# A change to a kernel

A Trainium2 kernel in Tile. Each change is traced through the code before it is run; then its result is given, and at the end why.

## The inputs

From the reference program:

~~~python
D_MODEL = 1024
BATCH = 1
SEQ = 2048
DEPTH = 2
CHUNK = 64
N_MIXERS = 2
CONV_WIDTH = 4
EPS = 1e-6
D_RNN = D_MODEL
LRU_BLOCKS = 8
LRU_BLOCK_W = D_RNN // LRU_BLOCKS
RG_C = 8.0
GDN_HEAD_DIM = 128
GDN_HEADS = max(4, D_MODEL // GDN_HEAD_DIM)
GDN_DK = GDN_HEAD_DIM
GDN_DV = GDN_HEAD_DIM
GDN_HK = GDN_HEADS * GDN_DK
GDN_HV = GDN_HEADS * GDN_DV
GDN_PROJ = 2 * GDN_HK + 2 * GDN_HV + 2 * GDN_HEADS
kernel_name = "hybrid_rglru_gdn_adaln_trunk"
_drawn_inputs = setup_inputs
def setup_inputs(seed: int = 0) -> dict:
    key = jax.random.key(seed)
    ks = jax.random.split(key, 24)
    n_a = (DEPTH + 1) // 2
    n_b = DEPTH // 2
    f32 = jnp.float32
    nrm = lambda k, shp, sc: jax.random.normal(k, shp, f32) * sc
    x = jax.random.normal(ks[0], (BATCH, SEQ, D_MODEL), f32)
    c = jax.random.normal(ks[1], (BATCH, D_MODEL), f32)
    ada_w = nrm(ks[2], (DEPTH, D_MODEL, 3 * D_MODEL), 0.5 * D_MODEL ** -0.5)
    ada_b = nrm(ks[3], (DEPTH, 3 * D_MODEL), 0.02)
    norm_g = 1.0 + nrm(ks[4], (DEPTH, D_MODEL), 0.02)
    final_g = 1.0 + nrm(ks[5], (D_MODEL,), 0.02)
    lru_in_w = nrm(ks[6], (n_a, D_MODEL, 2 * D_RNN), D_MODEL ** -0.5)
    lru_conv_w = nrm(ks[7], (n_a, CONV_WIDTH, D_RNN), CONV_WIDTH ** -0.5)
    lru_conv_b = nrm(ks[8], (n_a, D_RNN), 0.01)
    lru_gate_w = nrm(ks[9], (n_a, 2, LRU_BLOCKS, LRU_BLOCK_W, LRU_BLOCK_W), LRU_BLOCK_W ** -0.5)
    lru_gate_b = nrm(ks[10], (n_a, 2, D_RNN), 0.01)
    a_target = jax.random.uniform(ks[11], (n_a, D_RNN), f32, 0.9, 0.999)
    s_lam = a_target ** (1.0 / RG_C)
    lru_lambda = jnp.log(s_lam) - jnp.log1p(-s_lam)
    lru_out_w = nrm(ks[12], (n_a, D_RNN, D_MODEL), D_RNN ** -0.5)
    gdn_in_w = nrm(ks[13], (n_b, D_MODEL, GDN_PROJ), D_MODEL ** -0.5)
    gdn_conv_w = nrm(ks[14], (n_b, CONV_WIDTH, 2 * GDN_HK + GDN_HV), CONV_WIDTH ** -0.5)
    gdn_a_log = jnp.log(jax.random.uniform(ks[15], (n_b, GDN_HEADS), f32, 1.0, 16.0))
    dt = jnp.exp(jax.random.uniform(ks[16], (n_b, GDN_HEADS), f32, math.log(1e-3), math.log(1e-1)))
    gdn_dt_bias = dt + jnp.log(-jnp.expm1(-dt))
    gdn_onorm_g = 1.0 + nrm(ks[17], (n_b, GDN_DV), 0.02)
    gdn_out_w = nrm(ks[18], (n_b, GDN_HV, D_MODEL), GDN_HV ** -0.5)
    return {"x": x, "c": c, "ada_w": ada_w, "ada_b": ada_b, "norm_g": norm_g, "final_g": final_g,
            "lru_in_w": lru_in_w, "lru_conv_w": lru_conv_w, "lru_conv_b": lru_conv_b,
            "lru_gate_w": lru_gate_w, "lru_gate_b": lru_gate_b, "lru_lambda": lru_lambda,
            "lru_out_w": lru_out_w,
            "gdn_in_w": gdn_in_w, "gdn_conv_w": gdn_conv_w, "gdn_a_log": gdn_a_log,
            "gdn_dt_bias": gdn_dt_bias, "gdn_onorm_g": gdn_onorm_g, "gdn_out_w": gdn_out_w}
def setup_inputs(seed=0):
    import zlib
    import numpy as np
    out = dict(_drawn_inputs(seed))
    spreads = {}
    factors = {'norm_g': 5.979,
     'final_g': 2.689,
     'lru_conv_b': 5.013,
     'lru_gate_b': 22.152,
     'gdn_a_log': 4.158,
     'gdn_onorm_g': 30.142}
    for name, (base, spread) in spreads.items():
        noise = np.random.default_rng([zlib.crc32(name.encode()), seed]).standard_normal(out[name].shape)
        drawn = base * np.exp(spread * noise) if base else spread * noise
        out[name] = jnp.asarray(drawn.astype(out[name].dtype))
    for name, factor in factors.items():
        out[name] = (out[name] * factor).astype(out[name].dtype)
    return out
~~~

## The kernel

This version passes the check below. Parts that the changes do not touch are left out, as marked.

~~~python
from contextlib import ExitStack
import concourse.bass as bass
import concourse.tile as tile
from concourse import mybir
from concourse._compat import with_exitstack
from concourse.masks import make_identity
F32 = mybir.dt.float32
F32R = mybir.dt.float32r
BF16 = mybir.dt.bfloat16
AF = mybir.ActivationFunctionType
ALU = mybir.AluOpType
S = 2048
D = 1024
P = 128
KT = D // P
T = 1024
NU = S // T
TC = 512
NTC = T // TC
TB = TC // P
NB = T // P
NH = 8
ZS = ((1, 1, 1, 1, 1, 0, 0, 3), (1, 1, 1, 1, 1, 0, 0, 3))
AHEAD = 8
POOLED = ""
KINDS = "kvq"
TP = 5
TURN = 2
BLK = 2
KTN, QTN = 6, 5
EPS = 1e-6
# ... lines 32 to 35 left out
    def __init__(self, n):
        self.n, self.taken, self.freed = n, 0, {}
class Hold:
    def __init__(self, weave, slots, token, n):
        self.weave, self.slots, self.token, self.n = weave, slots, token, n
    def done(self):
        self.n -= 1
        if self.n == 0:
            self.weave.put(self.slots, self.token)
class Thread:
    def __init__(self, gen, prio, t):
        self.gen, self.prio, self.t, self.want = gen, prio, t, None
class Weave:
    SEEN = 0.92
    LAG = {"pe": 0.2, "act": 0.3, "dve": 0.3, "pool": 0.2}
    def __init__(self):
        self.free = dict.fromkeys(("pe", "act", "dve", "pool", "sp", "dma"), 0.0)
        self.threads = []
        self.now = 0.0
    def spawn(self, gen, prio, delay=0.0):
        th = Thread(gen, prio, self.now + delay)
        self.threads.append(th)
        self.advance(th, None)
    def advance(self, th, value):
        self.now = th.t
        try:
            th.want = th.gen.send(value)
        except StopIteration:
            self.threads.remove(th)
    def put(self, slots, token):
        slots.freed[token] = self.now
    def set(self, event, value=True):
        event.t, event.value = self.now, value
    def start(self, th):
        w = th.want
        if isinstance(w, Event):
            return None if w.t is None else max(th.t, w.t)
        if isinstance(w, Slots):
            last = w.taken - w.n
            if last < 0:
                return th.t
            return max(th.t, w.freed[last]) if last in w.freed else None
        return max(th.t, self.free.get(w[0], 0.0))
# ... lines 79 to 104 left out
def trunk_kernel(ctx, tc, x, c, ada_w, ada_b, ada_c, norm_c, final_g, w1, cw1, cb1, gate_w, gate_b, lam, ow1,
                 w2, wab, cw2, a_log, dt_bias, onorm, ow2, out):
    nc = tc.nc
    act, dve, pool, pe, sp = nc.scalar, nc.vector, nc.gpsimd, nc.tensor, nc.sync
    PSUM = bass.MemoryType.PSUM
    dram = ctx.enter_context(tc.tile_pool(name="dram", bufs=1, space=bass.MemoryType.DRAM))
    cp = ctx.enter_context(tc.tile_pool(name="cp", bufs=1))
    hp = ctx.enter_context(tc.tile_pool(name="hp", bufs=1))
    xp = ctx.enter_context(tc.tile_pool(name="xp", bufs=2))
    ps = ctx.enter_context(tc.tile_pool(name="ps", bufs=2, space=PSUM))
    pools = {}
    y_d = dram.tile([D, S], F32, name="y_d")
    x1_d = dram.tile([S, D], F32, name="x1_d")
    z_d = dram.tile([D, S], F32, name="z_d")
    o_d = dram.tile([S // P, P, KT, 4, 32], F32, name="o_d")
    gate_d = dram.tile([1, D], F32, name="gate_d")
    def f(ap):
        return ap.bitcast(F32)
    def flat(ap):
        return ap.rearrange("p a b -> p (a b)")
    ident = cp.tile([P, P], F32, name="ident")
    make_identity(nc, ident)
    ones = cp.tile([P, P], F32, name="ones")
    pool.memset(ones, 1.0)
    mhalf = cp.tile([P, 16], F32, name="mhalf")
    pool.memset(mhalf, -0.5)
    upper = cp.tile([P, P], F32, name="upper")
    pool.memset(upper, 1.0)
    pool.affine_select(out=upper, in_=upper, compare_op=ALU.is_ge, fill=0.0, base=0,
                       pattern=[[1, P]], channel_multiplier=-1)
    lstrict = cp.tile([P, P], F32R, name="lstrict")
    with tc.tile_pool(name="tri", bufs=1) as tri:
        low = tri.tile([P, P], F32, name="low")
        pool.memset(low, 1.0)
        pool.affine_select(out=low, in_=low, compare_op=ALU.is_gt, fill=0.0, base=0,
                           pattern=[[-1, P]], channel_multiplier=1)
        dve.tensor_copy(out=lstrict, in_=low)
    fold = cp.tile([32, 32], F32, name="fold")
    pool.memset(fold, 0.0)
    pool.tensor_tensor(fold[:, 0:16], ident[0:32, 0:16], ident[0:32, 16:32], ALU.add)
    c_col = cp.tile([P, KT], F32, name="c_col")
    cond = cp.tile([P, 2, 2, KT], F32, name="cond")
    sp2 = cp.tile([P, KT], F32, name="sp2")
    sp4n = cp.tile([P, KT], F32, name="sp4n")
    aexp = cp.tile([P, NH], F32, name="aexp")
    cw1_s = cp.tile([P, KT, 4], F32, name="cw1_s")
    cb1_s = cp.tile([P, KT], F32, name="cb1_s")
    gb_s = cp.tile([P, 2, KT], F32, name="gb_s")
    cw2_s = cp.tile([P, 24, 4], F32, name="cw2_s")
    onorm_s = cp.tile([P, 1], F32, name="onorm_s")
    dtb_s = cp.tile([P, NH], F32, name="dtb_s")
    carry1 = cp.tile([P, KT, 4], F32, name="carry1")
    hcar = cp.tile([P, KT], F32, name="hcar")
    carry2 = cp.tile([P, 24, 4], F32, name="carry2")
    states = [cp.tile([P, P], F32, name=f"state{h}") for h in range(NH)]
    tags = {"hf": ("xp", 2), "b4": ("xp", 4), "tt": ("xp", 2), "raw": ("xp", 2), "whi": ("xp", 2), "wlo": ("xp", 2),
            "ss": ("xp", 4), "rs": ("xp", 4)}
    tags |= {f"tf{n}": ("l1", 1) for n in range(6)}
    tags |= {t: ("ps", 2) for t in ("mm", "tp", "c", "d")}
    tags |= {t: ("l1", n) for t, n in {"xe1": 2, "xf1": 2, "tg": 4, "th": 2, "tz": 2, "gw": 1, "gh": 1, "gl": 1, "ada": 1, "ng": 1}.items()}
    tags |= {"yf": ("o1", 1), "yh": ("o1", 2), "yl": ("o1", 2), "xr": ("o1", 2), "g1": ("o1", 1)}
    tags |= {t: ("l2", n) for t, n in {
        "xe": 2, "xf": 2, "kt": KTN, "qt": QTN, "vt": 1, "ec": 2, "eh": 1, "el": 1, "ac": 4, "atn": 4, "kd": 4, "vn": 4,
        "rq": 4, "nk": 4, "oo": 2, "tblk": 1, "ttmp": 1, "tf": 2, "zt": 2, "t2": 2, "yt": 2, "so": 2, "ro": 2,
        "ssk": 2, "ssq": 2, "rk": 2, "cc": 2, "junk": 1, "ab": 1, "gin": 1, "gg": 1, "spe": 1, "spd": 1, "beta": 2,
        "gs": 2, "eg": 2}.items()}
    for t in ("xe", "xf", "vt", "ec", "eh", "el", "ab", "gin", "gg", "spe", "spd"):
        tags[t] = ("l2a", tags[t][1])
    tags |= {"g2": ("o2a", 1), "fg": ("o2a", 1), "xta": ("o2a", 2)}
    tags |= {"oh": ("o2", 3), "ol": ("o2", 3), "xt": ("o2", 4), "ot": ("o2", 2)}
    slots = {t: Slots(n) for t, (_, n) in tags.items()}
    slots["turn"] = Slots(TURN)
    pools.update(xp=xp, ps=ps)
    phase, early = ExitStack(), ExitStack()
    def enter(*names):
        for name in names:
            if name.endswith("a"):
                pools[name] = early.enter_context(tc.tile_pool(name=name, bufs=1, side="right"))
            else:
                pools[name] = phase.enter_context(tc.tile_pool(name=name, bufs=1))
    def tile_(shape, tag, name, dtype=F32):
        p, n = tags[tag]
        return pools[p].tile(shape, dtype, tag=tag, name=name, bufs=n)
    w = Weave()
    events = {}
    def ev(*key):
        return events.setdefault(key, Event())
    def put(tag, token):
        w.put(slots[tag], token)
    STT, EV, CP, TR, MM, M4 = 0.665, 0.605, 0.48, 0.109, 0.2163, 0.218
    KB = 1024
    def rsqrt(out, ssq, mul, n):
        pool.tensor_scalar(ssq, ssq, mul, EPS, ALU.mult, ALU.add)
        pool.tensor_tensor(out, ssq, mhalf[:, 0:n], ALU.pow)
    def softplus(out, src, e, d):
        m = out
        dve.tensor_scalar(m, src, 0.0, None, ALU.min)
        dve.scalar_tensor_tensor(m, m, 2.0, src, ALU.mult, ALU.subtract)
        act.activation(e, m, AF.Exp)
        dve.tensor_scalar(d, e, 2.0, None, ALU.add)
        dve.reciprocal(out=d, in_=d)
        dve.tensor_tensor(e, e, d, ALU.mult)
        dve.tensor_tensor(d, e, e, ALU.mult)
        dve.tensor_scalar(m, d, 2.0 / 17.0, 2.0 / 15.0, ALU.mult, ALU.add)
        for q in (13, 11, 9, 7, 5, 3, 1):
            dve.tensor_tensor(m, m, d, ALU.mult)
            dve.tensor_scalar(m, m, 2.0 / q, None, ALU.add)
        dve.tensor_tensor(m, m, e, ALU.mult)
        dve.scalar_tensor_tensor(out, src, 0.0, m, ALU.max, ALU.add)
    def finish_columns(layer, part, d, src):
        sl = slice(4 * d, 4 * d + 4)
        cl = cond[:, layer, part, sl]
        yield "dve", 0.08, 0.13
        dve.tensor_tensor(cl, src, ada_s[:, layer, part, sl], ALU.add)
        if part == 1:
            yield "dve", 0.08
            dve.scalar_tensor_tensor(cl, cl, 1.0, norm_s[:, layer, sl], ALU.add, ALU.mult)
        w.set(ev("cond", layer, part, d))
    def columns_of(acc, pt):
        for q in range(4):
            pe.matmul(pt[:, q:q + 1], lhsT=acc[:, q * P:(q + 1) * P], rhs=ones[:, 0:1], start=True, stop=True)
    FIRST = ((1, 0), (0, 0), (1, 1), (0, 1))
    def first_loads_thread():
        yield ev("small")
        for n, (part, d) in enumerate(FIRST):
# ... lines 230 to 232 left out
            raw = p.tile([P, KT, TC], F32, tag=f"h{'hl'[n % 2]}{'BC'[n // 2]}", name=f"ada{n}")
# ... lines 234 to 239 left out
    def arrive_thread(event, value=True):
        yield "none", w.free["dma"] + w.SEEN - w.now
        w.set(event, value)
    def first_small_thread():
# ... lines 244 to 249 left out
        th = tile_([P, KT], "ss", "c_th")
        act.activation(th, c_col, AF.Tanh, scale=0.5)
        yield "dve", 0.2
        dve.scalar_tensor_tensor(th, th, 1.0, c_col, ALU.add, ALU.mult)
# ... lines 254 to 259 left out
    def first_pe_thread():
        c_bc, ttok = yield ev("cbc")
        for n in (0, 2):
            raw = yield ev("adaraw", n)
            ctok = yield slots["c"]
            pt = ps.tile([P, TC], F32, tag="c", name="adaps")
# ... lines 266 to 272 left out
            dve.tensor_tensor(tmp, pt.rearrange("p (a b) -> p a b", b=P),
                              ident.unsqueeze(1).to_broadcast([P, 4, P]), ALU.mult)
            put("c", ctok)
            yield "dve", 0.61, 0.13
# ... lines 277 to 281 left out
    def first_dve_thread():
        yield ev("c")
        for n in (1, 3):
# ... lines 285 to 296 left out
            pt = ps.tile([P, 4], F32, tag="c", name="adac")
# ... lines 298 to 302 left out
    def columns_thread():
        lam_s = tile_([P, KT], "tf0", "lam_s")
        neg = tile_([P, KT], "tf1", "neg")
        alog_s = tile_([P, NH], "tf2", "alog_s")
        e, d = tile_([P, KT], "tf3", "sp_e"), tile_([P, KT], "tf4", "sp_d")
        yield ev("loaded", (("in1", 0), 0))
        for dst, src in ((cw1_s, cw1), (cb1_s, cb1), (gb_s, gate_b), (lam_s, lam), (cw2_s, cw2), (onorm_s, onorm),
                         (alog_s, a_log.to_broadcast([P, NH])), (dtb_s, dt_bias.to_broadcast([P, NH]))):
            yield "sp", 8 * KB, False
            sp.dma_start(out=dst, in_=src)
# ... lines 313 to 322 left out
        yield "act", 0.2
        act.activation(aexp, alog_s, AF.Exp)
        yield "dve", 0.1
        dve.tensor_scalar(aexp, aexp, -1.0, None, ALU.mult)
        w.set(ev("columns"))
    def row_halves_thread(parts):
        row = tile_([P, D], "g1", "gate0")
        yield ev("gw", 0, 2)
        for layer, part, d in parts:
            ttok = yield slots["tt"]
            acc = tile_([P, TC], "tt", "acc")
            for q in range(4):
# ... lines 335 to 345 left out
                put("raw", wtok)
            ptok = yield slots["tp"]
            yield "pe", 0.86
            pt = ps.tile([P, TC], F32, tag="tp", name="adapt")
# ... lines 350 to 392 left out
    def half_tiles(key, slot):
        p = pools["hc"] if slot == "C" else hp
        hh, hl = (p.tile([P, KT, TC], F32R, tag=f"h{q}{slot}", name=f"h{q}_{key[0]}") for q in "hl")
        w.set(ev("tiles", key), (hh, hl))
        return hh, hl
    def norm_thread(key, layer, src, t0, slot, before, after, xtags=("b4",) * TB, htag="hf"):
# ... lines 399 to 413 left out
        hh, hl = half_tiles(key, slot)
        for k in range(KT):
# ... lines 416 to 418 left out
            pt = ps.tile([P, TC], F32, tag=bank, name="tph")
# ... lines 420 to 442 left out
    def turned_thread(key, layer, src, t0, slot, before, between, after):
        for e in before:
            yield e
        t_d = dram.tile([KT, P, TC], F32, tag="xt_d", name="xt_d", bufs=2)
# ... lines 447 to 461 left out
        hh, hl = half_tiles(key, slot)
# ... lines 463 to 465 left out
    def reload_thread(key, t_d):
        for k in range(KT // 2):
            tok = yield slots["b4"]
            yield "sp", 512 * KB, False
            xk = tile_([P, 2, TC], "b4", "xk")
            sp.dma_start(out=xk, in_=t_d[2 * k:2 * k + 2].rearrange("k p t -> p k t"))
            w.spawn(arrive_thread(ev("xk", key, k), (xk, Hold(w, slots["b4"], tok, 2))), 0)
        w.set(ev("loaded", key))
    def later(gen):
        yield "none", w.free["dma"] + w.SEEN - w.now
        yield from gen
    def split_thread(layer, pt, release_, hh, hl, k, done, tag):
        for part in (1, 0):
            yield ev("cond", layer, part, k // 4)
# ... lines 480 to 482 left out
        act.activation(h, pt, AF.Identity, bias=cond[:, layer, 0, k:k + 1], scale=cond[:, layer, 1, k:k + 1])
# ... lines 484 to 499 left out
    def pair(a, b):
        return [(p, i) for i in range(NTC) for p in (a, b)]
# ... lines 502 to 515 left out
    def panel_load(name, p):
        layer, kind, h = p
        n = ("xz" if layer == 1 else "qkvz").index(kind) * KT + h
        rtok = yield slots["raw"]
        yield "sp", 512 * KB, False
        raw = tile_([P, KT, P], "raw", f"raw{n}")
        sp.dma_start(out=raw, in_=(w1 if layer == 1 else w2)[n])
        w.spawn(arrive_thread(ev("raw", name, p)), 0)
        return raw, rtok
# ... lines 525 to 564 left out
    def keep_thread(p, lo):
        kept = dram.tile([P, KT, P], F32, name=f"wlo_d{p[0]}{p[1]}{p[2]}")
        yield "sp", 512 * KB
        sp.dma_start(out=kept, in_=f(lo))
        w.set(ev("kept", p), kept)
    def products(pt, lhs, rhs, wait=None, dur=MM):
        for k in range(KT):
            if wait is not None:
                yield wait(k)
            for n, (a, b) in enumerate(((0, 0), (0, 1), (1, 0))):
                yield "pe", dur, 0.0
                pe.matmul(pt, lhsT=lhs[a][:, k, :], rhs=rhs[b][:, k, :], start=(k == 0 and n == 0),
                          stop=(k == KT - 1 and n == 2))
    def job(name, jobs, n):
# ... lines 579 to 581 left out
        hi, lo, htok, ltok = yield ev("w", name, p)
# ... lines 583 to 587 left out
        pt = ps.tile([P, TC], F32, tag="mm", name="mm")
# ... lines 589 to 601 left out
    def project_thread():
# ... lines 603 to 614 left out
        yield from out2_jobs()
    def taps(xe, xf, wc, j0=1):
        for j in range(j0, 4):
            yield "dve", STT, 0.13 if j < 3 else 0.27
            dve.scalar_tensor_tensor(xf, xe[:, 1 + j:1 + j + TC], wc[:, j:j + 1], xf, ALU.mult, ALU.add)
    def extend(xe, pt, mtok, carry, key, g):
        if g == 0:
            yield "pool", 0.1
# ... lines 623 to 633 left out
    def conv1_thread(u, n, i, pt, mtok):
        etok = yield slots["xe1"]
        xe = tile_([P, TC + 4], "xe1", "xe1")
        yield ev("columns")
        yield from extend(xe, pt, mtok, carry1[:, n, :], ("x", n), u * NTC + i)
        ftok = yield slots["xf1"]
        yield "pool", 0.76
        xf = tile_([P, TC], "xf1", "xf1")
        pool.tensor_scalar(xf, xe[:, 1:1 + TC], cw1_s[:, n, 0:1], cb1_s[:, n:n + 1], ALU.mult, ALU.add)
        yield from taps(xe, xf, cw1_s[:, n, :])
        put("xe1", etok)
        w.set(ev("xf", u, n, i), (xf, ftok))
    def z1_thread(u, n, i, pt, mtok):
        ztok = yield slots["tz"]
        yield "act", CP
        tz = tile_([P, TC], "tz", "tz")
        act.activation(tz, pt, AF.Tanh, scale=0.5)
        yield "dve", EV
        dve.scalar_tensor_tensor(tz, tz, 1.0, pt, ALU.add, ALU.mult)
        put("mm", mtok)
        w.set(ev("tz", u, n, i), (tz, ztok))
    def gates_thread(u, n, i):
        xf, ftok = yield ev("xf", u, n, i)
        gh, gl = yield ev("gw", u, n)
        etok = yield slots["xe1"]
        ltok = yield slots["xr"]
# ... lines 660 to 667 left out
        for g in range(2):
            ctok = yield slots["c"]
            yield "pe", 3 * MM
            pg = ps.tile([P, TC], F32, tag="c", name="pg")
# ... lines 672 to 682 left out
        act.activation(th, tr, AF.Tanh, bias=sp2[:, n:n + 1], scale=sp2[:, n:n + 1])
        yield "act", 0.71
        act.activation(tr, tr, AF.Exp, bias=sp4n[:, n:n + 1], scale=sp4n[:, n:n + 1])
# ... lines 686 to 695 left out
        act.activation(tr, tr, AF.Sqrt, scale=-0.25)
# ... lines 697 to 714 left out
        sp.dma_start(out=y_d[n * P:(n + 1) * P, t0:t0 + TC], in_=tz)
        put("tz", ztok)
        w.set(ev("y", u, n, i))
    def gate_thread(u, n, i, g, pg, ctok):
        tok = yield slots["tg"]
        yield "act", 0.6
        tg = tile_([P, TC], "tg", "tg")
        act.activation(tg, pg, AF.Tanh, bias=gb_s[:, g, n:n + 1], scale=0.5)
        put("c", ctok)
        w.set(ev("gate1", u, n, i, g), (tg, tok))
# ... lines 725 to 747 left out
    def out_weights_thread(key, src, d, scale, slot, before, after):
# ... lines 749 to 751 left out
        hi, lo = (p.tile([P, KT, TC], F32R, tag=f"h{q}{slot}", name=f"o{q}_{key}") for q in "hl")
        w.set(ev("owtiles", key, d), (hi, lo))
        for k in range(0, KT, 2):
# ... lines 755 to 757 left out
            sp.dma_start(out=raw, in_=src[d, :, k:k + 2, :])
            w.spawn(later(out_split_thread(key, d, k, raw, rtok, scale, hi, lo, after)), 3)
        w.set(ev("owissue", key, d))
        for k in range(0, KT, 2):
            yield ev("ow", key, d, k)
        w.set(ev("owt", key, d), (hi, lo))
    def out_split_thread(key, d, k, raw, rtok, scale, hi, lo, after):
        for e in after:
            yield e
        yield "act", 0.95
        act.activation(hi[:, k:k + 2, :], raw, AF.Copy, scale=scale)
        yield "dve", 1.2
        dve.scalar_tensor_tensor(lo[:, k:k + 2, :], raw, scale, f(hi[:, k:k + 2, :]), ALU.mult, ALU.subtract)
        put("raw", rtok)
        w.set(ev("ow", key, d, k))
    def y_thread():
        for b in range(S // P):
# ... lines 775 to 783 left out
            yh = tile_([P, KT, P], "yh", "yh", F32R)
            act.copy(yh, yf)
            ltok = yield slots["yl"]
            yield "dve", 1.14
            yl = tile_([P, KT, P], "yl", "yl", F32R)
            dve.tensor_tensor(yl, yf, f(yh), ALU.subtract)
            put("yf", tok)
            w.set(ev("yhl", b), (yh, yl, htok, ltok))
    def out1_jobs():
        nb = S // P
        jobs = [(b + q, d) for b in range(0, nb, 2) for d in range(2) for q in range(2)]
        for b, d in jobs:
            yh, yl, htok, ltok = yield ev("yhl", b)
            ow = yield ev("owtiles", 1, d)
            mtok = yield slots["mm"]
            pt = ps.tile([P, TC], F32, tag="mm", name="mmo")
            yield from products(pt, (yh, yl), ow, (lambda k: ev("ow", 1, d, k // 2 * 2)))
            if d == 1:
                put("yh", htok)
                put("yl", ltok)
            w.spawn(residual1_thread(b, d, pt, mtok), 3, 0.2)
            if b == nb - 1:
                w.set(ev("free", "out1", d))
    def residual1_thread(b, d, pt, mtok):
        xr, xtok = yield ev("xr", b, d)
        row = yield ev("gate", 0, d)
        yield "dve", EV
        dve.tensor_tensor(pt, pt, row[:, d * TC:(d + 1) * TC], ALU.mult)
        yield "dve", EV
        dve.tensor_tensor(xr, pt, xr, ALU.add)
        put("mm", mtok)
        yield "sp", 256 * KB
        sp.dma_start(out=x1_d[b * P:(b + 1) * P, d * TC:(d + 1) * TC], in_=xr)
        put("xr", xtok)
        w.set(ev("x1", b, d))
    def xr_thread():
        yield ev("lasthalves")
        nb = S // P
        for b, d in [(b + q, d) for b in range(0, nb, 2) for d in range(2) for q in range(2)]:
            xtok = yield slots["xr"]
            yield "sp", 256 * KB
            xr = tile_([P, TC], "xr", "xr")
            sp.dma_start(out=xr, in_=x[b * P:(b + 1) * P, d * TC:(d + 1) * TC])
            w.set(ev("xr", b, d), (xr, xtok))
    def phase1_end_thread():
        for b in range(S // P):
            for d in range(2):
                yield ev("x1", b, d)
        phase.close()
        enter("l2", "l2a")
        w.set(ev("l2"))
    def conv2_thread(u, kind, h, i, pt, mtok, rtok):
        yield ev("l2")
        idx = "qkv".index(kind) * NH + h
        etok = yield slots["xe"]
        xe = tile_([P, TC + 4], "xe", "xe")
        yield from extend(xe, pt, mtok, carry2[:, idx, :], (kind, h), u * NTC + i)
        ftok = yield slots["xf"]
        yield "pool", 0.68
        xf = tile_([P, TC], "xf", "xf")
        pool.tensor_scalar(xf, xe[:, 1:1 + TC], cw2_s[:, idx, 0:1], 0.0, ALU.mult, ALU.add)
        ttok = yield slots["tt"]
        if kind in POOLED:
            yield "act", CP
            tt = tile_([P, TC], "tt", "t1")
            act.activation(tt, xe[:, 2:2 + TC], AF.Copy, scale=cw2_s[:, idx, 1:2])
            yield "pool", 1.23
            pool.tensor_tensor(xf, xf, tt, ALU.add)
        yield from taps(xe, xf, cw2_s[:, idx, :], 2 if kind in POOLED else 1)
        put("xe", etok)
        yield "act", 0.53
        tt = tile_([P, TC], "tt", "tt")
        act.activation(tt, xf, AF.Tanh)
        if kind == "v":
            rtok = yield slots["vt"]
        yield "dve", EV
        r = tile_([P, TC], kind + "t", kind + "t")
        dve.scalar_tensor_tensor(r, tt, 1.0, xf, ALU.add, ALU.mult)
        put("xf", ftok)
        put("tt", ttok)
        w.set(ev(kind, u, h, i), (r, rtok))
    def zgate_thread(u, h, i, pt, mtok):
        ttok = yield slots["tt"]
        yield "act", CP
        tz = tile_([P, TC], "tt", "tz")
        act.activation(tz, pt, AF.Tanh, scale=0.5)
        yield "dve", EV
        dve.scalar_tensor_tensor(tz, tz, 1.0, pt, ALU.add, ALU.mult)
        put("mm", mtok)
        yield "sp", 256 * KB
        sp.dma_start(out=z_d[h * P:(h + 1) * P, u * T + i * TC:u * T + (i + 1) * TC], in_=tz)
        put("tt", ttok)
        w.set(ev("zd", u, h, i))
    def decay_thread(u):
# ... lines 878 to 881 left out
        sp.dma_start(out=wraw, in_=wab)
# ... lines 883 to 886 left out
        yield "dve", 0.2
        dve.tensor_tensor(whl[:, :, 16:32], wraw, f(whl[:, :, 0:16]), ALU.subtract)
        put("tt", ttok)
        ab = tile_([P, NB, 16], "ab", "ab")
        for i in range(NTC):
            hpr = yield ev("tiles", (("in2", u), i))
# ... lines 893 to 895 left out
            pab = ps.tile([32, TC], F32, tag="c", name="pab")
            for k in range(KT):
                for q in range(2):
                    yield "pe", MM, 0.0
                    pe.matmul(pab, lhsT=whl[:, k, :], rhs=hpr[q][:, k, :],
                              start=(k == 0 and q == 0), stop=(k == KT - 1 and q == 1))
            ttok = yield slots["tt"]
            yield "act", CP
            abt = tile_([32, TC], "tt", "abt")
            act.copy(abt, pab)
            put("c", mtok)
            ptok = yield slots["tp"]
            yield "pe", 0.78
            pb = ps.tile([P, TB, 32], F32, tag="tp", name="pb")
            for b in range(TB):
                pe.matmul(pb[:, b, :], lhsT=abt[:, b * P:(b + 1) * P], rhs=fold, start=True, stop=True)
            put("tt", ttok)
            yield "act", 0.2
            act.copy(ab[:, i * TB:(i + 1) * TB, :], pb[:, :, 0:16])
            put("tp", ptok)
        put("tf", ftok)
        yield "act", 0.2
        beta = tile_([P, NB, NH], "beta", "beta")
        act.activation(beta, ab[:, :, 8:16], AF.Tanh, scale=0.5)
        yield "dve", 0.2
        dve.tensor_scalar(beta, beta, 0.5, 0.5, ALU.mult, ALU.add)
        gin = tile_([P, NB, NH], "gin", "gin")
        gg = tile_([P, NB, NH], "gg", "gg")
        yield "dve", 6.8
        dve.tensor_tensor(gin, ab[:, :, 0:8], dtb_s.unsqueeze(1).to_broadcast([P, NB, NH]), ALU.add)
        softplus(flat(gg), flat(gin), tile_([P, NB * NH], "spe", "sp_e"), tile_([P, NB * NH], "spd", "sp_d"))
        dve.tensor_tensor(gg, gg, aexp.unsqueeze(1).to_broadcast([P, NB, NH]), ALU.mult)
        gs = tile_([P, 2, NB, NH], "gs", "gs", F32R)
        yield "dve", 0.3
        dve.tensor_copy(out=gs[:, 0], in_=gg)
        dve.tensor_tensor(gs[:, 1], gg, f(gs[:, 0]), ALU.subtract)
        ptok = yield slots["tp"]
        yield "pe", 0.75
        pgc = ps.tile([P, 2, NB * NH], F32, tag="tp", name="pgc")
        pe.matmul(pgc[:, 0, :], lhsT=upper, rhs=flat(gg), start=True, stop=True)
        pe.matmul(pgc[:, 1, :], lhsT=ones, rhs=flat(gg), start=True, stop=True)
        yield "act", 0.3
        eg = tile_([P, 2, NB, NH], "eg", "eg")
        act.activation(eg.rearrange("p a b c -> p a (b c)"), pgc, AF.Exp)
        put("tp", ptok)
        w.set(ev("dec", u), (beta, f(gs), eg))
    def key_thread(u, h, i):
        beta, gs, eg = yield ev("dec", u)
        etok = yield slots["ec"]
        ec = tile_([P, TB, P], "ec", "ec")
        ptok = yield slots["c"]
        pd = ps.tile([P, TB, P], F32, tag="c", name="pd")
        for b in range(0, TB, 2):
            ltok = yield slots["el"]
            es = [tile_([P, 2, P], "e" + q, "e" + q, F32R) for q in "hl"]
            for q in range(2):
                for d in range(2):
                    yield "pool", 0.355, 0.0 if q + d < 2 else 0.3
                    pool.tensor_scalar(es[q][:, d, :], upper, gs[:, q, i * TB + b + d, h:h + 1], 0.0,
                                       ALU.mult, ALU.add)
            yield "pe", MM
            for q in range(2):
                pe.matmul(flat(pd[:, b:b + 2, :]), lhsT=lstrict, rhs=flat(es[q]), start=(q == 0), stop=(q == 1))
            put("el", ltok)
        yield "act", CP
        act.activation(ec, pd, AF.Exp)
        put("c", ptok)
        kt, ktok = yield ev("k", u, h, i)
        ptok = yield slots["tp"]
        yield "pe", 4 * TR
        pk = ps.tile([P, TB, P], F32, tag="tp", name="pk")
        for b in range(TB):
            pe.transpose(out=pk[:, b, :], in_=kt[:, b * P:(b + 1) * P], identity=ident)
        dtok = yield slots["kd"]
        yield "act", CP
        kd = tile_([P, TB, P], "kd", "kd")
        act.copy(kd, pk)
        put("tp", ptok)
        stok = yield slots["ssk"]
        ss = tile_([P, TB], "ssk", "ssk")
        for b in range(TB):
            yield "act", 0.295, 0.0
            junk = tile_([P, P], "junk", "junk", BF16)
            act.activation(junk, kd[:, b, :], AF.Square, accum_out=ss[:, b:b + 1])
        rtok = yield slots["rk"]
        ctok = yield slots["cc"]
        ntok = yield slots["nk"]
        yield "pool", 1.5
        rr = tile_([P, TB], "rk", "rk")
        cc = tile_([P, TB], "cc", "cc")
        nk = tile_([P, TB], "nk", "nk")
        pool.tensor_copy(out=nk, in_=ss)
        rsqrt(rr, ss, 1.0, TB)
        put("ssk", stok)
        yield "pool", 0.5
        pool.tensor_tensor(cc, rr, rr, ALU.mult)
        pool.tensor_tensor(cc, cc, beta[:, i * TB:(i + 1) * TB, h], ALU.mult)
        for b in range(TB):
            yield "dve", 0.265, 0.0
            dve.scalar_tensor_tensor(ec[:, b, :], ec[:, b, :], cc[:, b:b + 1], upper, ALU.mult, ALU.mult)
        put("cc", ctok)
        ptok = yield slots["tp"]
        pkk = ps.tile([P, TB, P], F32, tag="tp", name="pkk")
        for b in range(TB):
            yield "pe", M4, 0.0
            kc = kt[:, b * P:(b + 1) * P]
            pe.matmul(pkk[:, b, :], lhsT=kc, rhs=kc, start=True, stop=True)
        atok = yield slots["ac"]
        yield "dve", EV
        ac = tile_([P, TB, P], "ac", "ac")
        dve.tensor_tensor(ac, pkk, ec, ALU.mult)
        put("tp", ptok)
        if i == 0:
            blk_d = dram.tile([NB * 4, 32, 32], F32, tag="blk_d", name="blk_d", bufs=2)
            w.set(ev("blk_d", u, h), blk_d)
        else:
            blk_d = yield ev("blk_d", u, h)
        for b in range(4):
            yield "sp", 16 * KB, b == 3
            q0 = b * NB + i * TB
            sp.dma_start(out=blk_d[q0:q0 + TB].rearrange("c j i -> j c i"),
                         in_=ac[32 * b:32 * b + 32, :, 32 * b:32 * b + 32])
        w.set(ev("blk", u, h, i))
        for b in range(TB):
            yield "act", 0.295, 0.0
            act.activation(kd[:, b, :], kd[:, b, :], AF.Copy, scale=ec[:, b, P - 1:P])
        yield "pool", 0.16
        pool.tensor_tensor(nk, nk, rr, ALU.mult)
        put("rk", rtok)
        w.set(ev("key", u, h, i), (kt, ktok, ac, atok, ec, etok, kd, dtok, nk, ntok))
    def norm_q_thread(u, h, i):
        qt, qtok = yield ev("q", u, h, i)
        q_d = yield from tokens_of(qt, "q_d")
        htok = yield slots["hf"]
        yield "sp", 256 * KB
        pq = tile_([P, TB, P], "hf", "pq")
        sp.dma_start(out=pq, in_=q_d.rearrange("b p d -> p b d"))
# ... lines 1033 to 1046 left out
    def tokens_of(ap, name):
        htok = yield slots["hf"]
        yield "dve", EV
        tb = tile_([P, TB * 4, 32], "hf", "tb")
        dve.transpose(out=tb, in_=ap.rearrange("p (a i) -> p a i", i=32))
        t_d = dram.tile([TB, P, P], F32, tag=name, name=name, bufs=4)
        dst = t_d.rearrange("b (c j) (r i) -> r j (b c) i", j=32, i=32)
        for r in range(4):
            yield "sp", 64 * KB, r == 3
            sp.dma_start(out=dst[r], in_=tb[32 * r:32 * r + 32])
        put("hf", htok)
        return t_d
    def value_thread(u, h, i):
        vt, vtok = yield ev("v", u, h, i)
        v_d = yield from tokens_of(vt, "v_d")
        put("vt", vtok)
        ntk = yield slots["vn"]
        yield "sp", 256 * KB
        vn = tile_([P, TB, P], "vn", "vn")
        sp.dma_start(out=vn, in_=v_d.rearrange("b p d -> p b d"))
        nk, ntok = (yield ev("key", u, h, i))[-2:]
        for b in range(TB):
            yield "act", 0.255, 0.0
            act.activation(vn[:, b, :], vn[:, b, :], AF.Copy, scale=nk[:, b:b + 1])
        put("nk", ntok)
        w.set(ev("vn", u, h, i), (vn, ntk))
    def query_thread(u, h, i):
        qt, qtok = yield ev("q", u, h, i)
        kt, ktok, ac, atok, ec, etok, kd, dtok = (yield ev("key", u, h, i))[:-2]
        ptok = yield slots["tp"]
        pqk = ps.tile([P, TB, P], F32, tag="tp", name="pqk")
        for b in range(TB):
            yield "pe", M4, 0.0
            pe.matmul(pqk[:, b, :], lhsT=kt[:, b * P:(b + 1) * P], rhs=qt[:, b * P:(b + 1) * P],
                      start=True, stop=True)
        xtok = yield slots["atn"]
        yield "dve", EV
        at = tile_([P, TB, P], "atn", "at")
        dve.tensor_tensor(at, pqk, ec, ALU.mult)
        put("tp", ptok)
        put("ec", etok)
        vn, ntk = yield ev("vn", u, h, i)
        toks = {"kt": ktok, "qt": qtok, "ac": atok, "atn": xtok, "kd": dtok, "vn": ntk}
        w.set(ev("parts", u, h, i), (kt, qt, ac, at, kd, vn, toks))
    def inverses_thread(u, h):
        for i in range(NTC):
# ... lines 1093 to 1105 left out
        for g in range(4):
            pool.memset(flat(t[32 * g:32 * g + 32])[:, 8 * g:256:33], 1.0)
        for j in range(31):
            r, c_ = 31 - j, j // 4 + 1
            tmp = tmp_[:, 0:r * c_].rearrange("p (a b) -> p a b", b=c_)
            dur = 0.065 + r * c_ / 960.0
            yield "dve", dur, 0.13
            dve.tensor_tensor(tmp, blk[:, j, j + 1:32].unsqueeze(2).to_broadcast([P, r, c_]),
                              t[:, j, 0:c_].unsqueeze(1).to_broadcast([P, r, c_]), ALU.mult)
            yield "dve", dur, 0.13
            dve.tensor_tensor(t[:, j + 1:32, 0:c_], t[:, j + 1:32, 0:c_], tmp, ALU.subtract)
        put("b4", btok)
        yield "dve", 0.33
        tr = tmp_.rearrange("p (a b) -> p a b", b=32)
        dve.tensor_copy(out=tr, in_=t.rearrange("p a b -> p b a"))
        tt_d = dram.tile([NB * 4, 32, 32], F32, tag="tt_d", name="tt_d", bufs=2)
# ... lines 1122 to 1126 left out
    def levels_thread(u, h):
        tt_d = yield ev("tt", u, h)
        acs = []
        for i in range(NTC):
            acs.append((yield ev("key", u, h, i))[2])
            for b in range(4):
                yield "sp", 16 * KB, i == NTC - 1 and b == 3
                q0 = b * NB + i * TB
                sp.dma_start(out=acs[i][32 * b:32 * b + 32, :, 32 * b:32 * b + 32],
                             in_=tt_d[q0:q0 + TB].rearrange("c j i -> j c i"))
# ... lines 1137 to 1149 left out
        px = ps.tile([P, NTC, TB, 32], F32, tag="c", name="px")
        for a in (0, 64):
            for i, b, ac in chunks:
                pe.matmul(px[a + 32:a + 64, i, b, :], lhsT=ac[a:a + 32, a + 32:a + 64],
                          rhs=tf[a:a + 32, i, b, 0:32], start=True, stop=True)
        yield "act", 0.33, 0.0
        act.activation(tf[32:64, :, :, 0:32], px[32:64], AF.Copy, scale=-1.0)
        yield "dve", 0.33
        dve.tensor_scalar(tf[96:128, :, :, 0:32], px[96:128], -1.0, None, ALU.mult)
# ... lines 1159 to 1161 left out
        pr = ps.tile([P, 2, NTC, TB, 32], F32, tag="c", name="pr")
        for a in (0, 64):
            for i, b, ac in chunks:
                pe.matmul(pr[a:a + 32, 0, i, b, :], lhsT=tf[a + 32:a + 64, i, b, 0:32],
                          rhs=ac[a + 32:a + 64, a + 32:a + 64], start=True, stop=True)
                if a == 0:
                    pe.matmul(pr[32:64, 1, i, b, :], lhsT=ac[32:64, 32:64], rhs=tf[32:64, i, b, 0:32],
                              start=True, stop=True)
        yield "act", 0.26, 0.0
        act.copy(tf[32:64, :, :, 0:32], pr[32:64, 1])
        yield "act", 0.2, 0.0
        act.copy(acs[0][64:96, :, 96:128], pr[64:96, 0, 0])
# ... lines 1174 to 1179 left out
        px = ps.tile([P, NTC, TB, 64], F32, tag="c", name="px2")
        for i, b, ac in chunks:
# ... lines 1182 to 1189 left out
        pr = ps.tile([P, NTC, TB, 64], F32, tag="c", name="pr2")
        for i, b, ac in chunks:
# ... lines 1192 to 1200 left out
    def release(tokens, *tags):
        for tag in tags:
            put(tag, tokens[tag])
    def recurrence_thread(u, h):
        beta, gs, eg = yield ev("dec", u)
        S_ = states[h]
        if u > 0:
            yield ev("state", u - 1, h)
        for i in range(NTC):
# ... lines 1210 to 1216 left out
            for b in range(TB):
# ... lines 1218 to 1223 left out
                else:
                    ptok = yield slots["d"]
                    yield "pe", 2 * M4
                    pp = ps.tile([P, 2, P], F32, tag="d", name="pp")
# ... lines 1228 to 1242 left out
                py = ps.tile([P, P], F32, tag="d", name="py")
# ... lines 1244 to 1253 left out
                pS = ps.tile([P, 2, P], F32, tag="d", name="pS")
# ... lines 1255 to 1270 left out
        w.set(ev("state", u, h))
    def output_thread(u, h, m, pp, hold, o, so, eg):
        if pp is None:
            pS, hold = yield ev("pS", u, h, m)
# ... lines 1275 to 1291 left out
        act.activation(junk, o, AF.Square, scale=rq[:, m % TB:m % TB + 1], accum_out=so)
# ... lines 1293 to 1336 left out
    def queries_end_thread():
        for i in range(NTC):
            yield ev("parts", NU - 1, NH - 1, i)
            yield ev("rq", NU - 1, NH - 1, i)
        early.close()
        enter("o2a")
        w.set(ev("o2a"))
    def phase2_end_thread():
        for h in range(NH):
            for i in range(NTC):
                yield ev("oput", h, i)
        phase.close()
        enter("o2")
        w.set(ev("o2"))
# ... lines 1351 to 1375 left out
        ltok = yield slots[ltag]
# ... lines 1377 to 1384 left out
    def xt_thread():
        for b in range(S // P):
            tag = "xta" if b < AHEAD else "xt"
            yield ev("o2a" if b < AHEAD else "o2")
            if b == 2:
                yield ev("owissue", 2, 1)
            tok = yield slots[tag]
            yield "sp", 512 * KB
            xt = tile_([P, D], tag, "xt2")
            sp.dma_start(out=xt, in_=x1_d[b * P:(b + 1) * P, :])
            w.set(ev("xt", b), (xt, tag, tok))
    def out2_jobs():
# ... lines 1397 to 1399 left out
        for b, q in jobs:
# ... lines 1401 to 1407 left out
            pt = ps.tile([P, n], F32, tag="mm", name="mmo")
# ... lines 1409 to 1465 left out
    def rows_thread():
        yield ev("o2a")
        for name, src in (("g2", gate_d), ("fg", final_g)):
            yield "sp", 512 * KB
            row = tile_([P, D], name, name)
            sp.dma_start(out=row, in_=src.to_broadcast([P, D]))
            w.set(ev("row", name), row)
            yield ev("owissue", 2, 1)
# ... lines 1474 to 1522 left out
_ORDER = ["x", "c", "ada_w", "ada_b", "ada_c", "norm_c", "final_g", "w1", "cw1", "cb1", "gate_w", "gate_b", "lam", "ow1",
# ... lines 1524 to 1527 left out
    def panels(w):
        return w.reshape(KT, P, w.shape[1] // P, P).transpose(2, 1, 0, 3)
    def cols(a):
        return a.reshape(a.shape[:-1] + (-1, P)).transpose((a.ndim,) + tuple(range(a.ndim)))
# ... lines 1532 to 1556 left out
def build(nc, arrays):
    args = [nc.dram_tensor(f"in_{n}", a.shape, mybir.dt.from_np(a.dtype), kind="ExternalInput").ap()
            for n, a in arrays.items()]
    args.append(nc.dram_tensor("out_0", (S, D), F32, kind="ExternalOutput").ap())
    with tile.TileContext(nc) as tc:
        trunk_kernel(tc, *args)
def kernel(**inputs):
    import concourse.bacc as bacc
    from concourse.bass_utils import run_bass_kernel_spmd
    arrays = layout(**inputs)
    nc = bacc.Bacc("TRN2", target_bir_lowering=False, num_devices=1)
    build(nc, arrays)
    r = run_bass_kernel_spmd(nc, [{f"in_{n}": a for n, a in arrays.items()}], core_ids=[0])
    return r.results[0]["out_0"].reshape(1, S, D)
~~~

## The check

Each version is built for the chip and then run in the instruction-level simulator with its race detector on. The run must end, and the outputs must be finite and agree with the reference within bounds. A version can fail by a data race, a semaphore race, a deadlock, NaN or inf, wrong values, a read of memory that it has not written, or a refusal by the build. The simulator fills memory that was never written with NaN and refuses most reads of bytes that still belong to an earlier tile. Tile gives a tile its slot at its first write; tiles of one tag take their slots in the order in which the code first writes them, while other ready work may be reordered; a deadlock over slots is found when the kernel is built. The race detector takes semaphore waits and drains, with what follows from them, as order. Queue order serves between TensorE's matmuls and transposes, except in the row-tile case below; on another engine it does not order a compute instruction's write after an earlier compute instruction's read, whatever the distance. It also counts as data races, when nothing orders them, two engines on one PSUM bank and 32-partition quadrant, reads included; two matmuls from different row tiles of one tiling mode into one bank and quadrant; and two Pool instructions in which different Q7 cores both read or both write the same 16 partitions, the cores being counted from each operand's start partition. A wait on an engine's compute instruction covers its earlier compute instructions. Most reads of SBUF or PSUM bytes last written under another tensor's name are refused, padding included.

## Change 1, to the kernel above

~~~diff
--- before.py
+++ after.py
@@ -132,13 +132,6 @@
     pool.memset(upper, 1.0)
     pool.affine_select(out=upper, in_=upper, compare_op=ALU.is_ge, fill=0.0, base=0,
                        pattern=[[1, P]], channel_multiplier=-1)
-    lstrict = cp.tile([P, P], F32R, name="lstrict")
-    with tc.tile_pool(name="tri", bufs=1) as tri:
-        low = tri.tile([P, P], F32, name="low")
-        pool.memset(low, 1.0)
-        pool.affine_select(out=low, in_=low, compare_op=ALU.is_gt, fill=0.0, base=0,
-                           pattern=[[-1, P]], channel_multiplier=1)
-        dve.tensor_copy(out=lstrict, in_=low)
     fold = cp.tile([32, 32], F32, name="fold")
     pool.memset(fold, 0.0)
     pool.tensor_tensor(fold[:, 0:16], ident[0:32, 0:16], ident[0:32, 16:32], ALU.add)
@@ -164,11 +157,11 @@
     tags |= {t: ("l1", n) for t, n in {"xe1": 2, "xf1": 2, "tg": 4, "th": 2, "tz": 2, "gw": 1, "gh": 1, "gl": 1, "ada": 1, "ng": 1}.items()}
     tags |= {"yf": ("o1", 1), "yh": ("o1", 2), "yl": ("o1", 2), "xr": ("o1", 2), "g1": ("o1", 1)}
     tags |= {t: ("l2", n) for t, n in {
-        "xe": 2, "xf": 2, "kt": KTN, "qt": QTN, "vt": 1, "ec": 2, "eh": 1, "el": 1, "ac": 4, "atn": 4, "kd": 4, "vn": 4,
+        "xe": 2, "xf": 2, "kt": KTN, "qt": QTN, "vt": 1, "ec": 3, "gr": 1, "ac": 4, "atn": 4, "kd": 4, "vn": 4,
         "rq": 4, "nk": 4, "oo": 2, "tblk": 1, "ttmp": 1, "tf": 2, "zt": 2, "t2": 2, "yt": 2, "so": 2, "ro": 2,
         "ssk": 2, "ssq": 2, "rk": 2, "cc": 2, "junk": 1, "ab": 1, "gin": 1, "gg": 1, "spe": 1, "spd": 1, "beta": 2,
         "gs": 2, "eg": 2}.items()}
-    for t in ("xe", "xf", "vt", "ec", "eh", "el", "ab", "gin", "gg", "spe", "spd"):
+    for t in ("xe", "xf", "vt", "ec", "gr", "ab", "gin", "gg", "spe", "spd"):
         tags[t] = ("l2a", tags[t][1])
     tags |= {"g2": ("o2a", 1), "fg": ("o2a", 1), "xta": ("o2a", 2)}
     tags |= {"oh": ("o2", 3), "ol": ("o2", 3), "xt": ("o2", 4), "ot": ("o2", 2)}
@@ -925,10 +918,6 @@
         dve.tensor_tensor(gin, ab[:, :, 0:8], dtb_s.unsqueeze(1).to_broadcast([P, NB, NH]), ALU.add)
         softplus(flat(gg), flat(gin), tile_([P, NB * NH], "spe", "sp_e"), tile_([P, NB * NH], "spd", "sp_d"))
         dve.tensor_tensor(gg, gg, aexp.unsqueeze(1).to_broadcast([P, NB, NH]), ALU.mult)
-        gs = tile_([P, 2, NB, NH], "gs", "gs", F32R)
-        yield "dve", 0.3
-        dve.tensor_copy(out=gs[:, 0], in_=gg)
-        dve.tensor_tensor(gs[:, 1], gg, f(gs[:, 0]), ALU.subtract)
         ptok = yield slots["tp"]
         yield "pe", 0.75
         pgc = ps.tile([P, 2, NB * NH], F32, tag="tp", name="pgc")
@@ -937,29 +926,38 @@
         yield "act", 0.3
         eg = tile_([P, 2, NB, NH], "eg", "eg")
         act.activation(eg.rearrange("p a b c -> p a (b c)"), pgc, AF.Exp)
+        yield "act", 0.3
+        gc = tile_([P, NH, NB], "gs", "gc")
+        act.copy(gc.rearrange("p h m -> p m h"), pgc[:, 0, :].rearrange("p (m h) -> p m h", h=NH))
         put("tp", ptok)
-        w.set(ev("dec", u), (beta, f(gs), eg))
+        ptok = yield slots["tp"]
+        yield "pe", 0.2
+        pgr = ps.tile([NH * NB, P], F32, tag="tp", name="pgr")
+        pe.transpose(out=pgr, in_=flat(gc), identity=ident)
+        yield "act", 0.3
+        gr = tile_([NH * NB, P], "gr", "gr")
+        act.copy(gr, pgr)
+        put("tp", ptok)
+        yield "act", 0.2
+        act.activation(flat(gc), flat(gc), AF.Copy, scale=-1.0)
+        g_d = dram.tile([NH, NB * P], F32, tag="g_d", name="g_d", bufs=2)
+        yield "sp", 32 * KB
+        sp.dma_start(out=g_d.rearrange("h (m t) -> (h m) t", t=P), in_=gr)
+        w.set(ev("grows", u), g_d)
+        w.set(ev("dec", u), (beta, gc, eg))
     def key_thread(u, h, i):
-        beta, gs, eg = yield ev("dec", u)
+        beta, gc, eg = yield ev("dec", u)
+        g_d = yield ev("grows", u)
         etok = yield slots["ec"]
+        yield "sp", 256 * KB
         ec = tile_([P, TB, P], "ec", "ec")
-        ptok = yield slots["c"]
-        pd = ps.tile([P, TB, P], F32, tag="c", name="pd")
-        for b in range(0, TB, 2):
-            ltok = yield slots["el"]
-            es = [tile_([P, 2, P], "e" + q, "e" + q, F32R) for q in "hl"]
-            for q in range(2):
-                for d in range(2):
-                    yield "pool", 0.355, 0.0 if q + d < 2 else 0.3
-                    pool.tensor_scalar(es[q][:, d, :], upper, gs[:, q, i * TB + b + d, h:h + 1], 0.0,
-                                       ALU.mult, ALU.add)
-            yield "pe", MM
-            for q in range(2):
-                pe.matmul(flat(pd[:, b:b + 2, :]), lhsT=lstrict, rhs=flat(es[q]), start=(q == 0), stop=(q == 1))
-            put("el", ltok)
-        yield "act", CP
-        act.activation(ec, pd, AF.Exp)
-        put("c", ptok)
+        sp.dma_start(out=ec, in_=g_d[h:h + 1, i * TC:(i + 1) * TC].to_broadcast([P, TC]))
+        for b in range(TB):
+            yield "act", 0.295, 0.0 if b < TB - 1 else 0.3
+            act.activation(ec[:, b, :], ec[:, b, :], AF.Exp, bias=gc[:, h, i * TB + b:i * TB + b + 1])
+        yield "pool", 0.7
+        pool.affine_select(out=ec, in_=ec, compare_op=ALU.is_ge, fill=0.0, base=0, pattern=[[0, TB], [1, P]],
+                           channel_multiplier=-1)
         kt, ktok = yield ev("k", u, h, i)
         ptok = yield slots["tp"]
         yield "pe", 4 * TR
@@ -991,8 +989,8 @@
         pool.tensor_tensor(cc, rr, rr, ALU.mult)
         pool.tensor_tensor(cc, cc, beta[:, i * TB:(i + 1) * TB, h], ALU.mult)
         for b in range(TB):
-            yield "dve", 0.265, 0.0
-            dve.scalar_tensor_tensor(ec[:, b, :], ec[:, b, :], cc[:, b:b + 1], upper, ALU.mult, ALU.mult)
+            yield "dve", 0.14, 0.0
+            dve.tensor_scalar(ec[:, b, :], ec[:, b, :], cc[:, b:b + 1], None, ALU.mult)
         put("cc", ctok)
         ptok = yield slots["tp"]
         pkk = ps.tile([P, TB, P], F32, tag="tp", name="pkk")
~~~

### Trace

1. The diff, hunk by hunk.
 - Constants: `lstrict` and the scoped pool `tri` with `low` go; `upper` stays.
 - Tags: `ec` goes from 2 to 3 buffers; `eh` and `el` go; `gr` (1 buffer) comes, in `l2a`.
 - `decay_thread`: the F32R pair `gs` [P, 2, NB, NH] goes. Now `gc` [P, NH, NB] takes tag `gs`, `pgr` [64, P] takes a `tp` bank, `gr` [64, P] is an SBUF tile, and `g_d` [8, 1024] is in DRAM with 2 buffers. Events `grows` and `dec` are set.
 - `key_thread` head: two matmuls per block pair and an Exp from bank `c` become a broadcast DMA into `ec`, four Exps with a bias, and one `affine_select` on Pool.
 - `key_thread` middle: `scalar_tensor_tensor` with `upper` becomes `tensor_scalar` by `cc` alone.

2. Are removed names still read? `lstrict` was used in `key_thread` only, in the matmul that went. `slots["el"]` and `put("el", ltok)` both went. The printed users of the `dec` tuple are `key_thread` and `recurrence_thread`, which unpacks `beta, gs, eg`; the latter's body is partly left out, so whether it reads `gs` is not visible. `upper` is still read by the `pgc` matmul.

3. Space. `ec` adds 2048 bytes per partition; `eh` and `el`, each [P, 2, P] F32R, free 2048. `gr` adds 512. Tag `gs` falls from 512 to 256 bytes in each of 2 buffers, freeing 512. `lstrict` frees 512 in `cp`. The sum does not grow, and `l2a` alone grows by 512.

4. Shapes and layout. `pgc[:, 0, :]` has columns m*8+h. `gc.rearrange("p h m -> p m h")` receives them, so flat `gc` has columns h*8+m. The transpose gives `pgr` row h*8+m, 128 columns: 512 bytes, one bank. `g_d.rearrange("h (m t) -> (h m) t")` row h*8+m is block m of head h. For h=0, i=0 columns 0..511 are blocks 0..3; for h=3, i=1 columns 512..1023 are blocks 4..7; for h=7, i=1, b=3 the bias is `gc[:, 7, 7:8]`. Row and bias name the same block each time.

5. Does the DMA accept `out=ec` of [P, 4, 128] against a source of [P, 512]? Each has 512 elements per partition in the same order. The Trainium skill does not say whether the builder demands equal shapes. No printed line settles it, so some doubt of a refusal remains.

6. Order inside `decay_thread`. The PE transpose reads positive `gc` before the in-place ACT negation is issued; Tile tracks that write after read and puts a wait on it. `act.copy(gr, pgr)` precedes the DMA from `gr` by a tracked dependency, and the DMA to `g_d` precedes the loads by the DRAM tile's tracking. The two ACT reads of `pgc` are on one engine after the PE write. `put("tp", ptok)` comes after both reads in program order, and the following `pgr` takes another `tp` slot.

7. Slot order. `gc` is first written once per unit, `g_d` once per unit with 2 buffers over u=0, 1, and `gr` once per unit. `key_thread` takes an `ec` token before the DMA, and `query_thread` returns it after `at` is formed. With `Slots(3)` matching three buffers there is no mismatch. The waits on `grows` and `dec` are set one after the other by the same thread, with no cycle.

8. Operand legality. `affine_select` on Pool touches `ec` in SBUF only; the pattern [[0, 4], [1, 128]] matches the free dims. The condition is t − p >= 0, which keeps t >= p, the same as `upper`. The transpose is F32 into F32 PSUM. ACT reads PSUM and writes SBUF. The `tensor_scalar` takes a [P, 1] F32 scalar. All are within the rules.

9. Does the value agree? Before, the matmul gave pd[j, i] = sum of g[k] over j < k <= i, taken directly, and exactly 0 for i < j. Hence Exp saw arguments <= 0 only. After, `ec` = exp(G[t] − G[p]), with G the cumulative sum within a 128-token block, over the full square. On the diagonal it is exp(0) = 1, provided the transposed row and the bias are equal; above it the arguments are <= 0 mathematically.

10. What happens below the diagonal, t < p? `aexp` is −exp(a_log), and softplus is positive, so g < 0 and G falls with the token. There G[t] − G[p] is positive. Its size depends on the inputs: `gdn_a_log` is log(U(1, 16)) multiplied by 4.158, so exp(a_log) = u^4.158, which for u = 8.5 is about 7300 and for u near 16 about 1e5. The projection input carries `norm_g` about 6, so the logit spreads by about 6 around a dt bias near −4. Softplus then averages about 0.9.

11. Numbers for a head with u = 8.5: G falls by about 6500 per token on average, and about 8e5 over a block. At p = 127, t = 0 the Exp argument is about 8e5. The fp32 exp overflows above about 88.7, so ACT writes +inf into `ec[:, b, :]` for most of the lower triangle. Even a head with factor 10 has about 9 per token, over 1000 across a block. With 8 heads this does not hinge on one draw.

12. Could the mask save it? `affine_select` selects the 0.0 fill instead of multiplying, so after it the entries are finite, and `dve.tensor_scalar` does not meet inf times 0. But the instruction before it has already written inf to SBUF, and Pool reads it. An inf on the way is itself a failure of the check if intermediate values are watched. The mask is applied one instruction too late for that.

13. Does the kept triangle stay accurate? With |G| near 8e5 the fp32 spacing is 0.0625; near 1e7 it is 1. When z = a + bias is about −10, a step's g may be below 1 in size, which is a sizeable share of tokens at that spread. The difference of two large rounded sums then has an error up to the spacing, so exp(G[t] − G[p]) for neighbours is off by several percent, or by a factor near e in the strongest heads. The old form summed only the interval. These weights enter `ac`, `at` and the `ec[:, b, P - 1:P]` scale of `kd`. This is a second fault, of finite wrong values, met later at the output comparison.

14. Ranking. The overflow comes in the first `key_thread` whose head has an appreciable decay, on every schedule. The cancellation shows only when outputs are compared. The DMA shape question would come at build but has no line behind it. No race or slot cycle was found in the printed lines. The forecast is inf on the way, with wrong values as the fallback if only outputs are watched.

Verdict before the run: it produces NaN or inf (chance of passing: 7 in 100).

### Result

The version produced NaN or inf.

~~~text
NonfiniteError: dt.float32@ec_5824_set:[[512, 128], [1, 128]]_acted has 7875 nonfinite elements, 48.065185546875%
~~~

## Trying a fix

Steps 10 to 12 found it: the 7875 nonfinite elements (48.07% of one [128, 128] block of `ec`) nearly fill the 8128 with t < p, written by the Exp. The mask must precede the Exp. Step 13's cancellation needs a bounded `gg`.

~~~diff
--- before.py
+++ after.py
@@ -919,4 +919,5 @@
         softplus(flat(gg), flat(gin), tile_([P, NB * NH], "spe", "sp_e"), tile_([P, NB * NH], "spd", "sp_d"))
         dve.tensor_tensor(gg, gg, aexp.unsqueeze(1).to_broadcast([P, NB, NH]), ALU.mult)
+        dve.tensor_scalar(gg, gg, -24.0, None, ALU.max)
         ptok = yield slots["tp"]
         yield "pe", 0.75
@@ -953,10 +954,10 @@
         ec = tile_([P, TB, P], "ec", "ec")
         sp.dma_start(out=ec, in_=g_d[h:h + 1, i * TC:(i + 1) * TC].to_broadcast([P, TC]))
+        yield "pool", 0.7
+        pool.affine_select(out=ec, in_=ec, compare_op=ALU.is_ge, fill=-30000.0, base=0, pattern=[[0, TB], [1, P]],
+                           channel_multiplier=-1)
         for b in range(TB):
             yield "act", 0.295, 0.0 if b < TB - 1 else 0.3
             act.activation(ec[:, b, :], ec[:, b, :], AF.Exp, bias=gc[:, h, i * TB + b:i * TB + b + 1])
-        yield "pool", 0.7
-        pool.affine_select(out=ec, in_=ec, compare_op=ALU.is_ge, fill=0.0, base=0, pattern=[[0, TB], [1, P]],
-                           channel_multiplier=-1)
         kt, ktok = yield ev("k", u, h, i)
         ptok = yield slots["tp"]
~~~

The bias is at most 128 * 24 = 3072, so a masked entry meets Exp below -26000 and becomes 0. Kept arguments are at most 0 apart from rounding. The clamp alters only decays already below exp(-24), about 4e-11, and holds the fp32 spacing of the sums to 2.4e-4. No tile or slot is added. The remaining risk is the output bound, since errors near 1e-4 stay in the weights, and the left-out lines of `recurrence_thread`. Chance of passing: 80 in 100.

The patched version passed the check.

The run confirms that masking before the Exp, together with the clamp of `gg`, removes the overflow, which cures the fault; the patched version was not run on a chip. The clamp at -24.0 came in the same try, so "Step 13's cancellation needs a bounded `gg`" is not proven: no printed run shows that cancellation without the clamp would exceed the bounds. The clamp has another part in the cure: the bias is added to the fill, so with `fill=-30000.0` and no clamp a bias above about 30089 would still overflow in the masked half, and step 11 estimates a bias of up to about 8e5. The clamp gives up exact per-token decays below exp(-24), in `eg` too, while the broadcast load stays.

## Why change 1 failed

The rule is the simulator's refusal of an activation's nonfinite result (`_acted`), taken from the message. Before the change, `upper` inside `es` and `lstrict` made the argument exactly 0 below the diagonal, and the later multiply by `upper` masked the resulting 1. In the failing version `affine_select` with `fill=0.0` selects and does not multiply, so a chip would likely get a finite `ec` (not run).

The trace in hindsight. Steps 10 to 12 decided it: positive arguments below the diagonal, overflow above 88.7, and "The mask is applied one instruction too late". Step 13's spacings, 0.0625 near 8e5 and 1 near 1e7, recount correctly, but its "This is a second fault, of finite wrong values" is borne out by no printed run, since the failing version stopped earlier and the patched version bounds `gg`. The same holds for step 14's fallback. The patched version settles step 5's doubt about the DMA shapes and step 2's about unprinted uses of `gs`, which rested on left-out lines. Step 11's decay per token was an estimate for an assumed u.

To carry over. When a masked decay exp(sum over an interval) is rewritten as exp(G[t] − G[p]) over a full square, check the sign of the argument in the discarded half, that the mask comes before the Exp and not after it, and that its fill stays far below zero after the largest bias is added.
